# A change to a kernel

A Trainium2 kernel in raw Bass. Each change is traced through the code before it is run; then its result is given, and at the end why.

## The inputs

From the reference program:

~~~python
D_MODEL = 1024
BATCH = 1
SEQ = 256
DEPTH = 1
CHUNK = 64
ATT_HEADS = 8
HEAD_DIM = 64
ATT_WIDTH = ATT_HEADS * HEAD_DIM
LRU_WIDTH = D_MODEL - ATT_WIDTH
LRU_BLOCKS = 8
LRU_BLOCK_DIM = LRU_WIDTH // LRU_BLOCKS
CONV_WIDTH = 4
LRU_C = 8.0
Q_BLOCK = 128
N_GROUPS = 4
EXPERTS_PER_GROUP = 8
TOP_K_INNER = 2
D_EXPERT = 256
RMS_EPS = 1e-6
IN_SIZES = (ATT_WIDTH, ATT_WIDTH, ATT_WIDTH, ATT_HEADS, LRU_WIDTH, LRU_WIDTH)
IN_COLS = sum(IN_SIZES)
DEPTH_2 = 4
N_MIXERS = 3
D_FF = 2816
NORM_EPS = 1e-6
HALF_STEP = 0.5
ML_HEADS = 4
ML_DQK = D_MODEL // 8
ML_DV = D_MODEL // 4
ML_CHUNK = 64
ML_CONV = 4
ML_GATE_CAP = 15.0
ML_IN = 2 * ML_HEADS * ML_DQK + 2 * ML_HEADS * ML_DV + 2 * ML_HEADS
RW_HEAD = 64
RW_HEADS = D_MODEL // RW_HEAD
RW_LORA_W = 64
RW_LORA_A = 64
RW_LORA_G = 128
RW_LN_EPS = 64e-5
RT_HEADS = 4
RT_DK = D_MODEL // RT_HEADS
RT_DV = 2 * RT_DK
RT_CHUNK = 128
RT_ROPE_BASE = 10000.0
RT_IN = 2 * RT_HEADS * RT_DK + 2 * RT_HEADS * RT_DV
F32 = jnp.float32
def setup_inputs(seed=0):
    out = dict(first_inputs(seed))
    for name, value in second_inputs(seed + 1).items():
        if name != "x":
            out[name + "_2"] = value
    return out
def setup_inputs(seed=0):
    import zlib
    import numpy as np
    out = dict(_drawn_inputs(seed))
    spreads = {}
    factors = {'b_a': 8.0, 'b_x': 4.278, 'b_group': 2.821}
    for name, (base, spread) in spreads.items():
        noise = np.random.default_rng([zlib.crc32(name.encode()), seed]).standard_normal(out[name].shape)
        drawn = base * np.exp(spread * noise) if base else spread * noise
        out[name] = jnp.asarray(drawn.astype(out[name].dtype))
    for name, factor in factors.items():
        out[name] = (out[name] * factor).astype(out[name].dtype)
    return out
~~~

## The kernel

This version passes the check below. Parts that the changes do not touch are left out, as marked.

~~~python
from contextlib import ExitStack
import concourse.bass as bass
import numpy as np
from concourse import mybir
F32, F32R, I32 = mybir.dt.float32, mybir.dt.float32r, mybir.dt.int32
ACT, ALU = mybir.ActivationFunctionType, mybir.AluOpType
AX = mybir.AxisListType.X
P, T, D = 128, 256, 1024
KT, TT = D // P, T // P
RING, BANKS = 3, 4
PW = 256
EPS = 1e-6
# ... lines 13 to 16 left out
GROUPS, PER_GROUP = 4, 8
EXPERTS = GROUPS * PER_GROUP
# ... lines 19 to 22 left out
RW_HEADS, RW_N, RW_CHUNK = 16, 64, 64
# ... lines 24 to 31 left out
VEC_TILES = -(-VEC_ROWS // P)
# ... lines 33 to 90 left out
        self.hidden = 0
        self.end = "load"
# ... lines 93 to 99 left out
        if self.end in ("plain", "norm"):
# ... lines 101 to 106 left out
        self.end = "ready"
# ... lines 108 to 111 left out
    def ends(self, kind, times=1.0, home=0):
        self.end, self.times, self.late, self.home = kind, times, [self.p - 2, self.p - 1], home
# ... lines 114 to 121 left out
def block_kernel(nc, d, out, consts, decays):
    ctx = ExitStack()
    with ctx:
        def sem(name):
            return ctx.enter_context(nc.semaphore(name))
# ... lines 127 to 133 left out
        X = sb("X", [P, TT, D])
        act_at = top[0]
        act_both = sb("act_both", [P, KT, 2 * T], F32R)
        act_hi, act_lo = act_both[:, :, 0:T], act_both[:, :, T:2 * T]
        mix_hi = sb("mix_hi", [P, KT, T], F32R)
        mix_lo = sb("mix_lo", [P, KT, T], F32R)
        raw = sb("raw", [P, RING, KT * PW])
        w_hi = sb("w_hi", [P, RING, KT * PW], F32R)
        w_lo = sb("w_lo", [P, RING, KT * PW], F32R)
        gain_offset = [top[0]]
        gain = sb("gain", [P, D])
        vecs = sb("vecs", [P, VEC_TILES * P])
# ... lines 146 to 159 left out
        scratch = sb("scratch", [P, TT, D])
        silu_out = sb("silu_out", [P, 2, 2 * T])
        gated = sb("gated", [P, 2, 2 * T])
# ... lines 163 to 179 left out
        bank = [ctx.enter_context(nc.psum_tensor(f"bank{i}", [P, 512], F32)) for i in range(BANKS)]
        acc = [ctx.enter_context(nc.psum_tensor(f"acc{i}", [P, 512], F32)) for i in range(BANKS)]
        raw_loaded = [sem(f"raw_loaded{i}") for i in range(RING)]
        hi_made = sem("hi_made")
        lo_made = sem("lo_made")
        tensor_done = sem("tensor_done")
        evacuated = [sem(f"evacuated{i}") for i in range(BANKS)]
# ... lines 187 to 206 left out
        hi_done = sem("hi_done")
        hidden_ready = sem("hidden_ready")
        weighted = sem("weighted")
# ... lines 210 to 225 left out
        def C(name, rows=P):
            a, n = CON[name]
            return con[0:rows, a:a + n]
# ... lines 229 to 231 left out
        ident = C("ident")
# ... lines 233 to 239 left out
        def col_view(slot, cols=PW, rows=P):
            return raw[0:rows, slot, 0:KT * cols].rearrange("p (k c) -> p k c", c=cols)
        def row_view(slot, rows=P, tiles=2):
            return raw[0:rows, slot, 0:tiles * D].rearrange("p (k c) -> p k c", c=D)
        def act_split(act, slot, loads, used, size=KT * PW, rows=P):
# ... lines 245 to 248 left out
        def dve_split(dve, p, slot, size=KT * PW, rows=P):
# ... lines 250 to 263 left out
        def pe_result_free(pe, n):
            if n >= BANKS:
                pe.wait_ge(evacuated[n % BANKS], n // BANKS)
        def wait_evacuated(eng, n):
            eng.wait_ge(evacuated[n % BANKS], n // BANKS + 1)
        def split_product(pe, dst, l_hi, l_lo, r_hi, r_lo, start, stop):
            pe.matmul(dst, l_hi, r_hi, start=start, stop=False)
            pe.matmul(dst, l_hi, r_lo, start=False, stop=False)
            return pe.matmul(dst, l_lo, r_hi, start=False, stop=stop)
        def pe_columns_T(pe, b, slot, hi=act_hi, lo=act_lo, wait=None):
# ... lines 274 to 282 left out
            def product(k, low):
                w = slice(k * PW + m * P, k * PW + m * P + P)
                if low:
                    return pe.matmul(bank[b][:, 0:T], w_lo[:, slot, w], act_hi[:, k, :], start=False, stop=False)
                return pe.matmul(bank[b][:, :], w_hi[:, slot, w], act_both[:, k, :], start=k == 0, stop=k == KT - 1)
# ... lines 288 to 292 left out
        def pe_columns_tok(pe, b, slot, hi=act_hi, lo=act_lo):
# ... lines 294 to 299 left out
        def pe_narrow_half(pe, n, t, a, cols, wait=None):
# ... lines 301 to 313 left out
        def pe_rows(pe, slot, k0, start, hi=mix_hi, lo=mix_lo):
            for k in range(2):
                for t in range(TT):
                    for half in range(2):
                        w, tok = slice(k * D + half * 512, k * D + half * 512 + 512), slice(t * P, t * P + P)
                        last = split_product(pe, acc[2 * t + half][:, :], hi[:, k0 + k, tok], lo[:, k0 + k, tok],
                                             w_hi[:, slot, w], w_lo[:, slot, w], start and k == 0, False)
            return last
# ... lines 322 to 345 left out
        def pe_project(pe, c, panels, columns, first=0, **more):
# ... lines 347 to 358 left out
        def act_high(act, c, t, scale, dst=act_hi):
# ... lines 360 to 624 left out
            def turn():
                pe_turn(pe, c, 0, quarter=4 * c.x, n=n)
# ... lines 627 to 813 left out
            def product(un, h, i):
                dve.wait_ge(silu_ready, 2 * i + (c.silus + un))
                for m in range(2):
                    half_sum(un, h, 1, m, i)
                    cols = slice(m * T, m * T + T)
                    dve.tensor_tensor(gated[:, h, cols], silu_out[:, h, cols], gated[:, h, cols],
                                      ALU.mult).then_inc(product_made, 1)
# ... lines 821 to 868 left out
        for name, (first, rows) in VEC.items():
# ... lines 870 to 931 left out
        A_PANELS = [("v", 0), ("v", 1), ("rec", 0), ("rec", 1), ("gate", 0), ("gate", 1), ("q", 0), ("k", 0), ("q", 1), ("k", 1)]
        A_PAN = {key: j for j, key in enumerate(A_PANELS)}
        A_OUT = [2, 3, 0, 1]
        MOE_PANEL = len(A_PANELS) + len(A_OUT)
# ... lines 936 to 974 left out
        def pool_att(pool, c):
# ... lines 976 to 990 left out
            for m, w in ((a_bd, d["w_a"]), (x_bd, d["w_x"])):
                for h in range(2):
                    src = w[0].rearrange("(t h) i j -> h i t j", h=2)[h]
# ... lines 994 to 1003 left out
        def pe_att(pe, c):
# ... lines 1005 to 1010 left out
            def result(*key):
                pe_result_free(pe, N[key])
                return bank[N[key] % BANKS]
# ... lines 1014 to 1032 left out
            def turn(h):
                b = result("turn", h)
                att_dve.wait(pe, ("probs", h))
                for j3, src in enumerate((T, 0, P)):
                    last = pe.transpose(b[:, j3 * P:j3 * P + P], probs[:, h % 4, src:src + P], ident)
                done(last)
            def values(pair):
# ... lines 1040 to 1100 left out
        def act_att(act, c):
# ... lines 1102 to 1108 left out
            def got(*key):
                act.wait_ge(tensor_done, E[key])
                return bank[N[key] % BANKS]
            def read(last, *key):
                last.then_inc(evacuated[N[key] % BANKS], 1)
# ... lines 1114 to 1128 left out
            def ahead(x, j):
                q = c.p + A_PAN[x, j] + RING
                act_split(act, q % RING, loads(q), E[x, j])
# ... lines 1132 to 1144 left out
                    act.wait_ge(tensor_done, E["turn", h - 4])
# ... lines 1146 to 1151 left out
                    act.wait_ge(tensor_done, E["values", (h - 4) // 2])
# ... lines 1153 to 1220 left out
        def dve_att(dve, c):
            own = own_dve
            def first_split(p):
                if p == 0:
                    dve.wait_ge(mix_turned, 1)
                    dve.tensor_copy(vecs[:, 0:MIX_ROWS], acc[3][:, 0:MIX_ROWS]).then_inc(mix_ready, 1)
# ... lines 1227 to 1230 left out
            def read(last, *key):
                last.then_inc(evacuated[N[key] % BANKS], 1)
            def ahead(x, j):
                q = c.p + A_PAN[x, j] + RING
                dve_split(dve, q, q % RING)
# ... lines 1236 to 1269 left out
                read(dve.tensor_tensor(mix_lo[:, pair, :], bank[N["values", pair] % BANKS][:, 0:T],
                                       mix_hi[:, pair, :].bitcast(F32), ALU.subtract), "values", pair)
            att_dve.done(dve.memset(rec_in[:, :, 0:3], 0.0), "padded")
            dve.wait_ge(f_high, 1)
            dve.tensor_tensor(f_lo[:, :, :], f_w[:, :, :], f_hi[:, :, :].bitcast(F32), ALU.subtract).then_inc(f_low, 1)
            dve.wait_ge(vec_turned, 1)
            dve.tensor_copy(vecs[:, MIX_ROWS:], acc[0][:, MIX_ROWS:VEC_TILES * P]).then_inc(vec_ready, 1)
# ... lines 1277 to 1301 left out
            dve.tensor_tensor(narrow_lo[:, :, :], narrow[:, :, :], narrow_hi[:, :, :].bitcast(F32),
                              ALU.subtract).then_inc(narrow_low, 1)
# ... lines 1304 to 1345 left out
            dve_split(dve, c.p + 13, (c.p + 13) % RING)
            low(3)
# ... lines 1348 to 1354 stand in the diff
            "moe", ("share", [P, PER_GROUP, T]), ("xhi", [P, 3, KT * P], F32R), ("xlo", [P, 3, KT * P], F32R),
            ("back", [P, 3, T], F32R), ("slot", [P, 3, TT, P]), ("take", [P, 3, TT, P]),
# ... lines 1357 to 1365 left out
        take_made, slot_made = sem("take_made"), sem("slot_made")
        gathered_hi = sem("gathered_hi")
# ... lines 1368 to 1396 stand in the diff
            c.ends("plain")
            c.late = [c.p - 2, c.p - 1]
        def moe_slab(p):
            at = (p - MOE_PANEL) % RAW_RING
            spare = {0: 1, RAW_RING - 1: 0}.get(at)
# ... lines 1402 to 1410 stand in the diff
            flat = {"G": d["w_gate"][0].rearrange("g e (k p) c -> (g e) p k c", p=P),
                    "U": d["w_up"][0].rearrange("g e (k p) c -> (g e) p k c", p=P),
                    "D": d["w_down"][0].rearrange("g e (k p) c -> (g e) p k c", p=P)}
            sp.wait_ge(lo_made, MOE_PANEL)
            sp.wait_ge(order_known, 1)
            first = [sp.value_load(g_id[0:1, r:r + 1], min_val=0, max_val=GROUPS - 1) * PER_GROUP for r in range(GROUPS)]
            for (kind, u), p in MOE_PAN.items():
# ... lines 1418 to 1429 stand in the diff
                pe_turn(pe, c, t)
# ... lines 1431 to 1437 left out
            c.norm()
# ... lines 1439 to 1451 stand in the diff
            pe.wait_ge(groups_known, 1)
            pe.matmul(b[:, 0:4], C("tri"), onehot[:, 0, :], start=True, stop=True)
            pe.matmul(b[:, 4:8], C("ones"), onehot[:, 0, :], start=True, stop=False)
            pe.matmul(b[:, 4:8], C("tri"), onehot[:, 1, :], start=False, stop=True)
# ... lines 1456 to 1462 stand in the diff
                for j, r in enumerate(ranks):
# ... lines 1464 to 1467 left out
            for j in range(4):
                b = result("share", j)
                for h in range(2):
                    e = 2 * j + h
                    for t in range(TT):
                        last = pe.matmul(b[:, h * T + t * P:h * T + t * P + P], combine[:, t, e:e + 1].to_broadcast([P, P]),
                                         ident, start=True, stop=True)
                last.then_inc(tensor_done, 1)
            b = result("weight")
            for r in range(3):
                for t in range(TT):
# ... lines 1479 to 1566 stand in the diff
            def split(p, used):
                m = p - MOE_PANEL
# ... lines 1569 to 1572 left out
                act.wait_ge(tensor_done, used)
# ... lines 1574 to 1591 stand in the diff
                               b[:, 0:(ranks[1] - ranks[0]) * T], ACT.Copy).then_inc(evacuated[N["back", i] % BANKS], 1)
            split(MOE_PANEL, c.e)
            for j in range(4):
                b = got("share", j)
                act.activation(share[:, 2 * j:2 * j + 2, :].rearrange("p a t -> p (a t)"), b[:, :],
# ... lines 1597 to 1650 stand in the diff
                    a = a.unsqueeze(len(a.shape))
                return a.to_broadcast([P, *shape])
# ... lines 1653 to 1657 left out
            def got(*key):
                dve.wait_ge(tensor_done, E[key])
                return bank[N[key] % BANKS] if key in N else None
            def read(last, *key):
                last.then_inc(evacuated[N[key] % BANKS], 1)
            def split(p):
# ... lines 1664 to 1667 left out
                dve.tensor_tensor(w_lo[:, p % RING, :], moe_slab(p), w_hi[:, p % RING, :].bitcast(F32),
                                  ALU.subtract).then_inc(lo_made, 1)
# ... lines 1670 to 1685 stand in the diff
                 "logits")
# ... lines 1687 to 1698 left out
            dve.tensor_tensor(e_all[:, :, :], inner[:, :, :], over(small[:, 2, :], TT, 8),
                              ALU.subtract).then_inc(router, 1)
# ... lines 1701 to 1718 left out
            own(dve.tensor_reduce(t_pos[:, :], t_cum[:, :, :], AX, ALU.add))
# ... lines 1720 to 1728 stand in the diff
            own(dve.tensor_reduce(small[:, 3, :], g_exp[:, :, :], AX, ALU.add))
# ... lines 1730 to 1740 left out
            for t in range(TT):
                last = dve.tensor_tensor(combine[:, t, :].rearrange("p (g e) -> p g e", g=GROUPS),
                                         over(t_rank[:, t, :], GROUPS, 8),
                                         w8[:, t, :].unsqueeze(1).to_broadcast([P, GROUPS, 8]), ALU.mult)
                if t == 0:
# ... lines 1746 to 1752 stand in the diff
            split(MOE_PANEL + 1)
            split(MOE_PANEL + 2)
# ... lines 1755 to 1821 stand in the diff
            c.crossed()
# ... lines 1823 to 1826 left out
        def pe_final(pe, c):
            p, n, quarter = c.p, c.n, c.quarter
            first, second = ((w_hi[:, q % RING, :], w_lo[:, q % RING, :]) for q in (p, p + 1))
# ... lines 1830 to 1832 left out
            pe.wait_ge(lo_made, p + 1)
            pe_half(pe, n % BANKS, first, 0, after_norm(pe, c, 0))
            pe_turn(pe, c, 1, quarter=quarter)
            pe_half(pe, n % BANKS, first, 1, after_norm(pe, c, 1)).then_inc(tensor_done, 1)
            pe_result_free(pe, n + 1)
            pe.wait_ge(lo_made, p + 2)
# ... lines 1839 to 1843 left out
        def pool_final(pool, c):
            pool_load_gain(pool, c, d["final_norm"])
            g0 = norm_col(0, 0)
            pool.tensor_tensor(first_gain[:, :], V("final", 0, KT), vecs[:, g0:g0 + KT], ALU.mult).then_inc(first_gain_made, 1)
# ... lines 1848 to 1859 left out
        def act_final(act, c):
# ... lines 1861 to 1864 left out
            def x_sum(first, t):
                act.wait_ge(x_quarter, first + 2 * t + 1)
# ... lines 1867 to 1877 left out
        def dve_final(dve, c):
# ... lines 1879 to 1886 left out
            def x_sum(first, t):
                dve.wait_ge(x_quarter, first + 2 * t + 2)
# ... lines 1889 to 1991 left out
        def pe_ml(pe, c, r):
            pe_cross_halves(pe, c, ML_HOME)
            N, E = ml_places(c)
            def result(*key):
                pe_result_free(pe, N[key])
                return bank[N[key] % BANKS]
# ... lines 1998 to 2077 left out
        def act_ml(act, c, r):
            act_cross(act, c, norm_col(3 * r, 2), home=ML_HOME)
            N, E = ml_places(c)
            def got(*key):
                act.wait_ge(tensor_done, E[key])
                return bank[N[key] % BANKS] if key in N else acc[key[1]]
            def read(last, *key):
                last.then_inc(evacuated[N[key] % BANKS], 1)
            def ahead(x, j):
                q = c.p + ML_PAN[x, j] + RING
                act_split(act, q % RING, loads(q), E[x, j])
# ... lines 2089 to 2162 left out
        def dve_ml(dve, c, r):
# ... lines 2164 to 2168 left out
            def got(*key):
                dve.wait_ge(tensor_done, E[key])
                return bank[N[key] % BANKS] if key in N else acc[key[1]]
            def read(last, *key):
                last.then_inc(evacuated[N[key] % BANKS], 1)
            def ahead(x, j):
                q = c.p + ML_PAN[x, j] + RING
                dve_split(dve, q, q % RING)
            def conv(j):
                wait_evacuated(dve, N["q", j])
                for tap in range(4):
                    for k in (2 * j, 2 * j + 1):
                        src, w = ml_in[:, k, tap:tap + T], V("ml_conv", (4 * r + tap) * 8 + k)
# ... lines 2182 to 2269 left out
        def pool_ml(pool, c, r):
# ... lines 2271 to 2274 left out
            flat = lambda a: a[:, :, :].rearrange("p t h -> p (t h)")
# ... lines 2276 to 2322 left out
            def result(*key):
                pe_result_free(pe, N[key])
                return bank[N[key] % BANKS]
# ... lines 2326 to 2457 left out
            def ahead(x, j):
                q = c.p + RT_PAN[x, j] + RING
                dve_split(dve, q, q % RING)
# ... lines 2461 to 2505 left out
                    dve.wait_ge(tensor_done, E["turn", h - 2, 1])
# ... lines 2507 to 2513 left out
                    dve.wait_ge(tensor_done, E["turn", h, i])
# ... lines 2515 to 2869 left out
            def got(*key):
                act.wait_ge(tensor_done, E[key])
                return bank[N[key] % BANKS]
            def read(last, *key):
                last.then_inc(evacuated[N[key] % BANKS], 1)
# ... lines 2875 to 2882 left out
            def ahead(p, used):
                if p == RW_PAN["l1"]:
                    act.wait_ge(rw_extra, 32)
                elif p == RW_PAN["l2"]:
                    act.wait_ge(rw_extra2, 32)
                q = p0 + p
                act_split(act, q % RING, loads(q), used)
# ... lines 2890 to 3031 left out
            def got(*key):
                dve.wait_ge(tensor_done, E[key])
                return bank[N[key] % BANKS]
            def read(last, *key):
                last.then_inc(evacuated[N[key] % BANKS], 1)
# ... lines 3037 to 3054 left out
            def ahead(p):
                dve_split(dve, p0 + p, (p0 + p) % RING)
# ... lines 3057 to 3162 left out
                dve.wait_ge(tensor_done, E["T", ch])
# ... lines 3164 to 3190 left out
                    read(dve.tensor_tensor(yt, yt, x[:, :], ALU.add), "X", ch, l)
# ... lines 3192 to 3223 left out
                read(dve.tensor_tensor(y, eight(b[:, k0 * L:k1 * L]), rw_g[:, k0:k1, tok], ALU.mult), "turn", *part)
# ... lines 3225 to 3398 left out
~~~

## The check

Each version is built for the chip and then run in the instruction-level simulator with its race detector on. The run must end, and the outputs must be finite and agree with the reference within bounds. A version can fail by a data race, a semaphore race, a deadlock, NaN or inf, wrong values, a read of memory that it has not written, or a refusal by the build. The simulator fills memory that was never written with NaN and refuses most reads of bytes that still belong to an earlier tile.

## Change 1, to the kernel above

~~~diff
--- before.py
+++ after.py
@@ -1348,7 +1348,6 @@
             att_moved(c)
         RAW_MORE = 2
         RAW_RING = RING + RAW_MORE
-        DENSE = PER_GROUP
         (share, moe_xhi, moe_xlo, moe_back, moe_slot, moe_take, moe_raw, logits, onehot, pick, picked, inner, e_all, w8,
          combine, g_exp, small, g_key, g_above, g_rank, g_place, g_prod, g_id, t_prod, t_rank, t_pos, t_cum, t_slot,
          weight) = layout(
@@ -1368,29 +1367,37 @@
         product_ready = sem("product_ready")
         out_hi, out_lo = sem("out_hi"), sem("out_lo")
         moe_loaded = [sem(f"moe_loaded{i}") for i in range(RAW_RING)]
+        EXEC = [(r, e) for e in range(PER_GROUP) for r in (0, 3)] + [(r, e) for r in (1, 2) for e in range(PER_GROUP)]
+        SPARSE = (3, 1, 2)
+        HALF = P // 2
         MOE_PAN = {}
-        for u in range(EXPERTS):
-            for key in [("G", u), ("U", u)] + [("D", u - 1)] * (u > 0):
+        for i in range(EXPERTS):
+            for key in [("G", i)] + [("D", i - 2)] * (i > 1) + [("U", i)]:
                 MOE_PAN[key] = MOE_PANEL + len(MOE_PAN)
-        MOE_PAN["D", EXPERTS - 1] = MOE_PANEL + len(MOE_PAN)
-        GATHERS = [(r, half) for r in (1, 2, 3) for half in range(2)]
+        for i in (EXPERTS - 2, EXPERTS - 1):
+            MOE_PAN["D", i] = MOE_PANEL + len(MOE_PAN)
+        GATHERS = [(r, half) for r in SPARSE for half in range(2)]
         MOE_ORDER = [("logits",), ("count",)] + [("gather", *g) for g in GATHERS[:2]]
         MOE_ORDER += [("back", 0), ("back", 1)] + [("share", j) for j in range(4)] + [("weight",)]
-        MOE_GATHER = {}
-        for u in range(EXPERTS + 1):
-            if u < EXPERTS:
-                MOE_ORDER += [("G", u)] + [("T", u - 1)] * (u > DENSE) + [("U", u)]
-            if 0 < u < EXPERTS:
-                MOE_ORDER += [("D0", u - 1)] * (u > DENSE)
-                MOE_ORDER += [("T", u)] * (u == EXPERTS - 1)
-                MOE_ORDER += [("D", u - 1)]
-            if 1 <= u <= 4:
-                MOE_GATHER[u] = GATHERS[1 + u]
-                MOE_ORDER += [("gather", *GATHERS[1 + u])]
-        MOE_ORDER += [("D0", EXPERTS - 1), ("D", EXPERTS - 1), ("end",)]
+        MOE_SETUP = len(MOE_ORDER)
+        MOE_GATHER = {2 + 2 * j: g for j, g in enumerate(GATHERS[2:])}
+        MOE_USE, uses = {}, 0
+        for i, (r, e) in enumerate(EXEC):
+            MOE_ORDER += [("G", i)] + [("T", i - 1)] * (i > 0 and EXEC[i - 1][0] > 0)
+            MOE_ORDER += ([("D0", i - 2)] * (EXEC[i - 2][0] > 0) + [("D", i - 2)]) * (i > 1)
+            gathers = [("gather", *MOE_GATHER[i])] if i in MOE_GATHER else []
+            MOE_ORDER += [("U", i)] + gathers
+            for key in [("G", i), ("U", i)] + gathers:
+                uses += not (r and key == ("U", i))
+                MOE_USE[key] = uses - 1
+        MOE_ORDER += [("D0", EXPERTS - 2), ("T", EXPERTS - 1), ("D", EXPERTS - 2), ("D0", EXPERTS - 1), ("D", EXPERTS - 1), ("end",)]
         MOE_DONE = {k: j for j, k in enumerate(MOE_ORDER)}
-        MOE_RES = {k: j for j, k in enumerate(k for k in MOE_ORDER if k[0] not in ("D", "D0", "T", "end")
-                                              and not (k[0] in "GU" and k[1] >= DENSE))}
+        MOE_RES = {k: j for j, k in enumerate(MOE_ORDER[:MOE_SETUP])}
+        MOE_NTH = {i: sum(1 for x in EXEC[:i + 1] if x[0]) for i in range(EXPERTS)}
+        LAST_OF = {r: max(i for i, x in enumerate(EXEC) if x[0] == r) for r in SPARSE}
+        part_free = [sem(f"part_free{i}") for i in range(2)]
+        low_copied, rows_summed = sem("low_copied"), sem("rows_summed")
+        low_rows, row_sums = scratch[0:HALF, 0, 0:512], scratch[0:HALF, 0, 512:1024]
         def moe_moved(c):
             c.p += 3 * EXPERTS; c.n += len(MOE_RES); c.e += len(MOE_ORDER)
             c.hi += EXPERTS; c.hidden += EXPERTS
@@ -1402,9 +1409,9 @@
             if spare is not None:
                 return moe_raw[:, spare, :]
             return raw[:, (MOE_PANEL + 3 * EXPERTS + at - 1) % RING, :]
-        def moe_out_banks(N):
-            last = [bank[N[k, DENSE - j] % BANKS] for j in (2, 1) for k in "GU"]
-            return last[0:2], last[2:4]
+        def moe_banks(c):
+            n = c.n + len(MOE_RES)
+            return [bank[(n + j) % BANKS] for j in range(2)], [bank[(n + j) % BANKS] for j in (2, 3)]
         def moe_places(c):
             return ({k: c.n + j for k, j in MOE_RES.items()}, {k: c.e + j + 1 for k, j in MOE_DONE.items()})
         def sp_moe(sp, c):
@@ -1418,12 +1425,13 @@
                 at = (p - MOE_PANEL) % RAW_RING
                 if p >= MOE_PANEL + RAW_RING:
                     sp.wait_ge(lo_made, p - (RAW_RING - 1))
-                src = flat[kind][bass.ds(first[u // PER_GROUP] + u % PER_GROUP, 1)].rearrange("a p k c -> p (a k) c")
+                r, e = EXEC[u]
+                src = flat[kind][bass.ds(first[r] + e, 1)].rearrange("a p k c -> p (a k) c")
                 dst = moe_slab(p).rearrange("p (k c) -> p k c", c=D if kind == "D" else PW)
                 sp.dma_start(dst, src).then_inc(moe_loaded[at], 16)
         def pe_moe(pe, c):
             N, E = moe_places(c)
-            part, outs = moe_out_banks(N)
+            parts, outs = moe_banks(c)
             hidden0 = c.hidden
             pe.wait_ge(narrow_low, 1)
             for t in range(TT):
@@ -1439,13 +1447,22 @@
             def result(*key):
                 pe_result_free(pe, N[key])
                 return bank[N[key] % BANKS]
-            def gather(r, half):
-                b = result("gather", r, half)
-                pe.wait_ge(take_made, r)
+            def part(*key):
+                return parts[MOE_USE[key] % 2]
+            def part_ready(*key):
+                use = MOE_USE[key]
+                if use < 2:
+                    pe_result_free(pe, c.n + use)
+                else:
+                    pe.wait_ge(part_free[use % 2], use // 2)
+                return part(*key)
+            def gather(r, half, b):
+                cols = HALF if r == 3 else P
+                pe.wait_ge(take_made, SPARSE.index(r) + 1)
                 for k in range(4):
                     for t in range(TT):
                         col = (4 * half + k) * P
-                        last = pe.matmul(b[:, k * P:k * P + P], X[:, t, col:col + P], moe_take[:, r - 1, t, :],
+                        last = pe.matmul(b[:, k * cols:k * cols + cols], X[:, t, col:col + P], moe_take[:, r - 1, t, 0:cols],
                                          start=t == 0, stop=t == 1)
                 last.then_inc(tensor_done, 1)
             b = result("count")
@@ -1456,7 +1473,7 @@
             pe.matmul(b[:, 8:12], C("ones"), onehot[:, 0, :], start=True, stop=False)
             pe.matmul(b[:, 8:12], C("ones"), onehot[:, 1, :], start=False, stop=True).then_inc(tensor_done, 1)
             for g in GATHERS[:2]:
-                gather(*g)
+                gather(*g, result("gather", *g))
             pe.wait_ge(slot_made, 1)
             for i, ranks in enumerate(((0, 1), (2,))):
                 b = result("back", i)
@@ -1479,88 +1496,106 @@
                     last = pe.matmul(b[:, 8 * r:8 * r + 8], moe_slot[:, r, t, :], combine[:, t, 8 * r + 8:8 * r + 16],
                                      start=t == 0, stop=t == 1)
             last.then_inc(tensor_done, 1)
-            def columns(kind, u):
-                p = MOE_PAN[kind, u]
+            c.n += len(MOE_RES)
+            def columns(kind, i):
+                p, r = MOE_PAN[kind, i], EXEC[i][0]
                 slot = p % RING
                 pe.wait_ge(lo_made, p + 1)
-                if u < DENSE:
-                    pe_columns_T(pe, N[kind, u] % BANKS, slot).then_inc(tensor_done, 1)
-                    return
-                r, dst = u // PER_GROUP - 1, part[u % 2][:, PW * (kind == "U"):PW * (kind == "U") + PW]
-                for k in range(KT):
-                    w, x = slice(k * PW, k * PW + PW), slice(k * P, k * P + P)
-                    last = split_product(pe, dst, moe_xhi[:, r, x], moe_xlo[:, r, x], w_hi[:, slot, w], w_lo[:, slot, w],
-                                         k == 0, k == KT - 1)
+                if r == 0 or kind == "G":
+                    part_ready(kind, i)
+                b = part(kind, i)
+                if r == 0:
+                    for m in range(2):
+                        for k in range(KT):
+                            w = slice(k * PW + m * P, k * PW + m * P + P)
+                            last = split_product(pe, b[:, m * T:m * T + T], w_hi[:, slot, w], w_lo[:, slot, w],
+                                                 act_hi[:, k, :], act_lo[:, k, :], k == 0, k == KT - 1)
+                else:
+                    dst = b[:, PW * (kind == "U"):PW * (kind == "U") + PW]
+                    for k in range(KT):
+                        w, x = slice(k * PW, k * PW + PW), slice(k * P, k * P + P)
+                        if r == 3:
+                            pe.matmul(dst, moe_xhi[:, 2, x], w_hi[:, slot, w], start=k == 0, stop=False)
+                            last = pe.matmul(dst, moe_xhi[:, 2, x], w_lo[:, slot, w], start=False, stop=k == KT - 1)
+                        else:
+                            last = split_product(pe, dst, moe_xhi[:, r - 1, x], moe_xlo[:, r - 1, x], w_hi[:, slot, w],
+                                                 w_lo[:, slot, w], k == 0, k == KT - 1)
                 last.then_inc(tensor_done, 1)
-            def turn(u):
-                pe.wait_ge(product_ready, u - DENSE + 1)
+            def turn(i):
+                rows = HALF if EXEC[i][0] == 3 else P
+                pe.wait_ge(product_ready, MOE_NTH[i])
                 for m in range(2):
-                    last = pe.transpose(part[u % 2][:, m * P:m * P + P], gated[:, u % 2, m * P:m * P + P], ident)
+                    last = pe.transpose(part("G", i)[:, m * rows:m * rows + rows], gated[0:rows, i % 2, m * P:m * P + P],
+                                        ident[0:rows, 0:rows])
                 last.then_inc(tensor_done, 1)
-            def half_rows(u, half):
-                p, e, r = MOE_PAN["D", u], u % PER_GROUP, u // PER_GROUP
-                slot = p % RING
+            def rows_ready(i):
+                pe.wait_ge(lo_made, MOE_PAN["D", i] + 1)
+                pe.wait_ge(hidden_ready, hidden0 + i + 1)
+            def half_rows(i, half):
+                r, e = EXEC[i]
+                slot = MOE_PAN["D", i] % RING
                 if half == 0:
-                    pe.wait_ge(lo_made, p + 1)
-                    pe.wait_ge(hidden_ready, hidden0 + u + 1)
-                    if e == 0 and r > 1:
-                        pe.wait_ge(out_lo, 2 * (r - 1))
+                    rows_ready(i)
+                    if e == 0:
+                        s = SPARSE.index(r)
+                        if s:
+                            pe.wait_ge(out_lo, 2 * s)
+                        else:
+                            pe_result_free(pe, c.n + 2)
+                            pe_result_free(pe, c.n + 3)
                 for k in range(2):
-                    w, x = slice(k * D + half * 512, k * D + half * 512 + 512), 2 * (u % 2) + k
-                    last = split_product(pe, outs[half][:, :], mix_hi[:, x, 0:P], mix_lo[:, x, 0:P], w_hi[:, slot, w],
-                                         w_lo[:, slot, w], e == 0 and k == 0, e == PER_GROUP - 1 and k == 1)
+                    w, x = slice(k * D + half * 512, k * D + half * 512 + 512), 2 * (i % 4) + k
+                    start, stop = e == 0 and k == 0, e == PER_GROUP - 1 and k == 1
+                    if r == 3:
+                        pe.matmul(outs[half][:, :], mix_hi[:, x, 0:P], w_hi[:, slot, w], start=start, stop=False)
+                        last = pe.matmul(outs[half][:, :], mix_hi[:, x, 0:P], w_lo[:, slot, w], start=False, stop=stop)
+                    else:
+                        last = split_product(pe, outs[half][:, :], mix_hi[:, x, 0:P], mix_lo[:, x, 0:P], w_hi[:, slot, w],
+                                             w_lo[:, slot, w], start, stop)
                 last.then_inc(tensor_done, 1)
-            def rows(u):
-                p = MOE_PAN["D", u]
-                pe.wait_ge(lo_made, p + 1)
-                pe.wait_ge(hidden_ready, hidden0 + u + 1)
-                pe_rows(pe, p % RING, 2 * (u % 2), u == 0).then_inc(tensor_done, 1)
-            def scatter(r):
+            def rows(i):
+                if EXEC[i][0]:
+                    half_rows(i, 0)
+                    half_rows(i, 1)
+                else:
+                    rows_ready(i)
+                    pe_rows(pe, MOE_PAN["D", i] % RING, 2 * (i % 4), i == 0).then_inc(tensor_done, 1)
+            def scatter(s):
+                r, last_one = SPARSE[s], s == 2
                 for t in range(TT):
                     for half in range(2):
                         if t == 0:
-                            pe.wait_ge(out_lo, 2 * (r - 1) + half + 1)
+                            pe.wait_ge(out_lo, 2 * s + half + 1)
                         to, cols = moe_back[:, r - 1, t * P:t * P + P], slice(half * 512, half * 512 + 512)
                         pe.matmul(acc[2 * t + half][:, :], to, moe_xhi[:, r - 1, cols], start=False, stop=False)
-                        last = pe.matmul(acc[2 * t + half][:, :], to, moe_xlo[:, r - 1, cols], start=False, stop=r == 3)
-                        if r == 3:
+                        last = pe.matmul(acc[2 * t + half][:, :], to, moe_xlo[:, r - 1, cols], start=False, stop=last_one)
+                        if last_one:
                             last.then_inc(tensor_done if t == half == 1 else acc_done, 1)
-            for u in range(EXPERTS):
-                if u < DENSE:
-                    pe_result_free(pe, N["G", u])
-                elif u == DENSE:
-                    wait_evacuated(pe, N["G", DENSE - 2])
-                elif u == DENSE + 1:
-                    wait_evacuated(pe, N["U", DENSE - 2])
-                columns("G", u)
-                if u > DENSE:
-                    turn(u - 1)
-                if u < DENSE:
-                    pe_result_free(pe, N["U", u])
-                columns("U", u)
-                if u > DENSE + 1 and u % PER_GROUP == 1:
-                    scatter(u // PER_GROUP - 1)
-                if 1 <= u <= DENSE:
-                    rows(u - 1)
-                elif u > DENSE:
-                    if u == DENSE + 1:
-                        for kind in "GU":
-                            wait_evacuated(pe, N[kind, DENSE - 1])
-                    half_rows(u - 1, 0)
-                    if u == EXPERTS - 1:
-                        turn(u)
-                    half_rows(u - 1, 1)
-                if u in MOE_GATHER:
-                    gather(*MOE_GATHER[u])
+            for i in range(EXPERTS):
+                columns("G", i)
+                if i and EXEC[i - 1][0]:
+                    turn(i - 1)
+                if i > 1:
+                    rows(i - 2)
+                columns("U", i)
+                for s, r in enumerate(SPARSE):
+                    if i == LAST_OF[r] + 3:
+                        scatter(s)
+                if i in MOE_GATHER:
+                    gather(*MOE_GATHER[i], part_ready("gather", *MOE_GATHER[i]))
+            half_rows(EXPERTS - 2, 0)
+            turn(EXPERTS - 1)
+            half_rows(EXPERTS - 2, 1)
             half_rows(EXPERTS - 1, 0)
             half_rows(EXPERTS - 1, 1)
-            scatter(3)
+            scatter(2)
+            c.n -= len(MOE_RES)
             moe_moved(c)
         def act_moe(act, c):
             g = VEC["ffn_norm"][0]
             act_cross(act, c, g)
             N, E = moe_places(c)
-            part, outs = moe_out_banks(N)
+            parts, outs = moe_banks(c)
             def got(*key):
                 act.wait_ge(tensor_done, E[key])
                 return bank[N[key] % BANKS] if key in N else None
@@ -1574,18 +1609,21 @@
                 act.activation(w_hi[:, p % RING, :], moe_slab(p), ACT.Copy).then_inc(hi_made, 1)
             def ahead(kind, u):
                 split(MOE_PAN[kind, u] + RING, E[kind, u])
-            def gather(r, half):
-                b = got("gather", r, half)
+            def part(*key):
+                return parts[MOE_USE[key] % 2]
+            def gather(r, half, b):
+                act.wait_ge(tensor_done, E["gather", r, half])
+                cols = HALF if r == 3 else P
                 for j in range(4):
                     k = 4 * half + j
-                    last = act.activation(moe_xhi[:, r - 1, k * P:k * P + P], b[:, j * P:j * P + P], ACT.Copy,
+                    last = act.activation(moe_xhi[:, r - 1, k * P:k * P + cols], b[:, j * cols:j * cols + cols], ACT.Copy,
                                           scale=vecs[:, g + k:g + k + 1])
                 last.then_inc(gathered_hi, 1)
             act.wait_ge(router, 1)
             own_act(act.activation(g_exp[:, :, :], g_exp[:, :, :], ACT.Exp))
             act.activation(e_all[:, :, :], e_all[:, :, :], ACT.Exp).then_inc(router, 1)
             for r, half in GATHERS[:2]:
-                gather(r, half)
+                gather(r, half, bank[N["gather", r, half] % BANKS])
             for i, ranks in enumerate(((0, 2), (2, 3))):
                 b = got("back", i)
                 act.activation(moe_back[:, ranks[0]:ranks[1], :].rearrange("p a t -> p (a t)"),
@@ -1597,54 +1635,55 @@
                                ACT.Copy).then_inc(evacuated[N["share", j] % BANKS], 1)
             split(MOE_PANEL + 1, c.e)
             split(MOE_PANEL + 2, c.e)
-            def hidden_hi(u):
-                h = u % 2
-                if u < DENSE:
-                    wait_evacuated(act, N["U", u])
-                    act.activation(mix_hi[:, 2 * h:2 * h + 2, :].rearrange("p a b -> p (a b)"), gated[:, h, :],
-                                   ACT.Copy).then_inc(hi_done, 1)
-                else:
-                    got("T", u)
-                    act.activation(mix_hi[:, 2 * h:2 * h + 2, 0:P], part[h][:, 0:2 * P].rearrange("p (a b) -> p a b", a=2),
-                                   ACT.Copy).then_inc(hi_done, 1)
-            def outputs(u):
-                r = u // PER_GROUP - 1
+            def hidden_hi(i):
+                r, h, x = EXEC[i][0], i % 2, slice(2 * (i % 4), 2 * (i % 4) + 2)
+                if r == 0:
+                    act.wait_ge(dense_made, EXEC[i][1] + 1)
+                    act.activation(mix_hi[:, x, :].rearrange("p a b -> p (a b)"), gated[:, h, :], ACT.Copy).then_inc(hi_done, 1)
+                    return
+                act.wait_ge(tensor_done, E["T", i])
+                rows = HALF if r == 3 else P
+                act.activation(mix_hi[:, x, 0:rows], part("G", i)[:, 0:2 * rows].rearrange("p (a b) -> p a b", a=2),
+                               ACT.Copy).then_inc(hi_done, 1)
+            def outputs(i):
+                r = EXEC[i][0]
                 for half, kind in enumerate(("D0", "D")):
-                    got(kind, u)
-                    act.activation(moe_xhi[:, r, half * 512:half * 512 + 512], outs[half][:, :],
+                    act.wait_ge(tensor_done, E[kind, i])
+                    act.activation(moe_xhi[:, r - 1, half * 512:half * 512 + 512], outs[half][:, :],
                                    ACT.Copy).then_inc(out_hi, 1)
-            for u in range(DENSE):
-                b = got("G", u)
-                act.activation(silu_out[:, u % 2, :], b[:, :], ACT.Silu).then_inc(evacuated[N["G", u] % BANKS], 1)
-                ahead("G", u)
-                ahead("U", u)
-                hidden_hi(u)
-                if u:
-                    ahead("D", u - 1)
-                if u in MOE_GATHER:
-                    gather(*MOE_GATHER[u])
-            for u in range(DENSE, EXPERTS):
-                if u > DENSE:
-                    hidden_hi(u - 1)
-                ahead("G", u)
-                got("U", u)
-                act.activation(silu_out[:, u % 2, 0:PW], part[u % 2][:, 0:PW], ACT.Silu).then_inc(silu_made, 1)
-                if u < EXPERTS - 1:
-                    ahead("U", u)
-                    if u > DENSE and u % PER_GROUP == 0:
-                        outputs(u - 1)
-                    ahead("D", u - 1)
+            for i, (r, e) in enumerate(EXEC):
+                if r == 0:
+                    act.wait_ge(tensor_done, E["G", i])
+                    act.activation(silu_out[:, i % 2, :], part("G", i)[:, :], ACT.Silu).then_inc(part_free[MOE_USE["G", i] % 2], 1)
+                if i:
+                    hidden_hi(i - 1)
+                ahead("G", i)
+                if i > 1:
+                    ahead("D", i - 2)
+                    if i - 2 in LAST_OF.values():
+                        outputs(i - 2)
+                if r:
+                    act.wait_ge(tensor_done, E["U", i])
+                    src = part("G", i)[:, 0:PW]
+                    if r == 3:
+                        act.activation(low_rows, part("G", i)[HALF:P, :], ACT.Copy).then_inc(low_copied, 1)
+                        act.wait_ge(rows_summed, e + 1)
+                        src = row_sums[:, 0:PW]
+                    rows = HALF if r == 3 else P
+                    act.activation(silu_out[0:rows, i % 2, 0:PW], src, ACT.Silu).then_inc(silu_made, 1)
+                ahead("U", i)
+                if i in MOE_GATHER:
+                    gather(*MOE_GATHER[i], part("gather", *MOE_GATHER[i]))
             hidden_hi(EXPERTS - 1)
-            ahead("U", EXPERTS - 1)
             outputs(EXPERTS - 1)
             moe_moved(c)
-        silu_made = sem("silu_made")
+        silu_made, dense_made = sem("silu_made"), sem("dense_made")
         def dve_moe(dve, c):
             own = own_dve
             g = VEC["ffn_norm"][0]
             dve_cross(dve, c, g)
             N, E = moe_places(c)
-            part, outs = moe_out_banks(N)
+            parts, outs = moe_banks(c)
             hi0 = c.hi
             def over(a, *shape):
                 for _ in range(len(shape) + 1 - len(a.shape)):
@@ -1670,16 +1709,19 @@
             def ahead(kind, u):
                 split(MOE_PAN[kind, u] + RING)
             gathered = [0]
-            def gather(r, half):
-                b = bank[N["gather", r, half] % BANKS]
+            def part(*key):
+                return parts[MOE_USE[key] % 2]
+            def gather(r, half, b):
                 gathered[0] += 1
                 dve.wait_ge(gathered_hi, gathered[0])
+                cols = HALF if r == 3 else P
                 for j in range(4):
                     k = 4 * half + j
-                    x = slice(k * P, k * P + P)
-                    last = dve.scalar_tensor_tensor(moe_xlo[:, r - 1, x], b[:, j * P:j * P + P], vecs[:, g + k:g + k + 1],
+                    x = slice(k * P, k * P + cols)
+                    to = moe_xhi[:, r - 1, k * P + HALF:k * P + P] if r == 3 else moe_xlo[:, r - 1, x]
+                    last = dve.scalar_tensor_tensor(to, b[:, j * cols:j * cols + cols], vecs[:, g + k:g + k + 1],
                                                     moe_xhi[:, r - 1, x].bitcast(F32), ALU.mult, ALU.subtract)
-                read(last, "gather", r, half)
+                return last
             b = got("logits")
             rows = bias[:, 0:36].unsqueeze(1).to_broadcast([P, TT, 36])
             read(dve.tensor_tensor(logits[:, :, :], b[:, 0:72].rearrange("p (t c) -> p t c", t=TT), rows, ALU.add),
@@ -1720,9 +1762,10 @@
             dve.tensor_tensor(t_slot[:, :, :], t_rank[:, :, :], over(t_pos[:, :], TT, GROUPS),
                               ALU.mult).then_inc(slots_known, 1)
             dve.wait_ge(slots_known, 1)
-            for r in range(3):
+            for r in SPARSE:
+                cols = HALF if r == 3 else P
                 for t in range(TT):
-                    last = dve.tensor_scalar(moe_take[:, r, t, :], C("slot"), t_slot[:, t, r + 1:r + 2],
+                    last = dve.tensor_scalar(moe_take[:, r - 1, t, 0:cols], C("slot")[:, 0:cols], t_slot[:, t, r:r + 1],
                                              rstd[:, 2 + t:3 + t], ALU.is_equal, ALU.mult)
                 last.then_inc(take_made, 1)
             dve.wait_ge(router, 2)
@@ -1746,7 +1789,7 @@
                     own(last)
             last.then_inc(router, 1)
             for r, half in GATHERS[:2]:
-                gather(r, half)
+                read(gather(r, half, bank[N["gather", r, half] % BANKS]), "gather", r, half)
             split(MOE_PANEL)
             b = got("weight")
             read(dve.tensor_copy(weight[:, :, :].rearrange("p r e -> p (r e)"), b[:, 0:24]), "weight")
@@ -1755,67 +1798,75 @@
             wait_evacuated(dve, N["weight",])
             for j in range(4):
                 wait_evacuated(dve, N["share", j])
-            def product(u):
-                h = u % 2
-                if u < DENSE:
-                    wait_evacuated(dve, N["G", u])
-                    b = got("U", u)
+            def product(i):
+                (r, e), h = EXEC[i], i % 2
+                if r == 0:
+                    use = MOE_USE["G", i]
+                    dve.wait_ge(part_free[use % 2], use // 2 + 1)
                     s = silu_out[:, h, :].rearrange("p (a b) -> p a b", b=T)
-                    dve.tensor_tensor(s, s, share[:, u, :].unsqueeze(1).to_broadcast([P, 2, T]),
+                    dve.tensor_tensor(s, s, share[:, e, :].unsqueeze(1).to_broadcast([P, 2, T]),
                                       ALU.mult).then_inc(weighted, 1)
-                    dve.wait_ge(weighted, u + 1)
-                    read(dve.tensor_tensor(gated[:, h, :], silu_out[:, h, :], b[:, :], ALU.mult), "U", u)
-                else:
-                    r, e = u // PER_GROUP - 1, u % PER_GROUP
-                    dve.wait_ge(silu_made, u - DENSE + 1)
-                    dve.scalar_tensor_tensor(gated[:, h, 0:PW], silu_out[:, h, 0:PW], weight[:, r, e:e + 1],
-                                             part[h][:, PW:2 * PW], ALU.mult, ALU.mult).then_inc(product_ready, 1)
-            def hidden_lo(u):
-                h = u % 2
-                dve.wait_ge(hi_done, hi0 + u + 1)
-                if u < DENSE:
-                    dve.tensor_tensor(mix_lo[:, 2 * h:2 * h + 2, :].rearrange("p a b -> p (a b)"), gated[:, h, :],
-                                      mix_hi[:, 2 * h:2 * h + 2, :].rearrange("p a b -> p (a b)").bitcast(F32),
+                    dve.wait_ge(weighted, e + 1)
+                    dve.wait_ge(tensor_done, E["U", i])
+                    dve.tensor_tensor(gated[:, h, :], silu_out[:, h, :], part("U", i)[:, :], ALU.mult).then_inc(dense_made, 1)
+                    dve.wait_ge(dense_made, e + 1)
+                    dve.nop().then_inc(part_free[MOE_USE["U", i] % 2], 1)
+                    return
+                up, rows = part("U", i)[:, PW:2 * PW], P
+                if r == 3:
+                    dve.wait_ge(low_copied, e + 1)
+                    dve.tensor_tensor(row_sums, part("G", i)[0:HALF, :], low_rows, ALU.add).then_inc(rows_summed, 1)
+                    dve.wait_ge(rows_summed, e + 1)
+                    up, rows = row_sums[:, PW:2 * PW], HALF
+                dve.wait_ge(silu_made, MOE_NTH[i])
+                dve.scalar_tensor_tensor(gated[0:rows, h, 0:PW], silu_out[0:rows, h, 0:PW], weight[0:rows, r - 1, e:e + 1],
+                                         up, ALU.mult, ALU.mult).then_inc(product_ready, 1)
+            def hidden_lo(i):
+                r, h, x = EXEC[i][0], i % 2, slice(2 * (i % 4), 2 * (i % 4) + 2)
+                dve.wait_ge(hi_done, hi0 + i + 1)
+                if r == 0:
+                    dve.tensor_tensor(mix_lo[:, x, :].rearrange("p a b -> p (a b)"), gated[:, h, :],
+                                      mix_hi[:, x, :].rearrange("p a b -> p (a b)").bitcast(F32),
                                       ALU.subtract).then_inc(hidden_ready, 1)
-                else:
-                    dve.tensor_tensor(mix_lo[:, 2 * h:2 * h + 2, 0:P], part[h][:, 0:2 * P].rearrange("p (a b) -> p a b", a=2),
-                                      mix_hi[:, 2 * h:2 * h + 2, 0:P].bitcast(F32), ALU.subtract).then_inc(hidden_ready, 1)
-            def outputs(u):
-                r = u // PER_GROUP - 1
+                    return
+                rows = HALF if r == 3 else P
+                to = mix_hi[:, x, HALF:P] if r == 3 else mix_lo[:, x, 0:P]
+                dve.tensor_tensor(to, part("G", i)[:, 0:2 * rows].rearrange("p (a b) -> p a b", a=2),
+                                  mix_hi[:, x, 0:rows].bitcast(F32), ALU.subtract).then_inc(hidden_ready, 1)
+                dve.wait_ge(hidden_ready, c.hidden + i + 1)
+                dve.nop().then_inc(part_free[MOE_USE["G", i] % 2], 1)
+            def outputs(i):
+                r = EXEC[i][0]
                 for half in range(2):
                     cols = slice(half * 512, half * 512 + 512)
-                    dve.wait_ge(out_hi, 2 * r + half + 1)
-                    dve.tensor_tensor(moe_xlo[:, r, cols], outs[half][:, :], moe_xhi[:, r, cols].bitcast(F32),
+                    dve.wait_ge(out_hi, 2 * SPARSE.index(r) + half + 1)
+                    dve.tensor_tensor(moe_xlo[:, r - 1, cols], outs[half][:, :], moe_xhi[:, r - 1, cols].bitcast(F32),
                                       ALU.subtract).then_inc(out_lo, 1)
-            for u in range(DENSE):
-                ahead("G", u)
-                product(u)
-                ahead("U", u)
-                hidden_lo(u)
-                if u:
-                    ahead("D", u - 1)
-                if u in MOE_GATHER:
-                    gather(*MOE_GATHER[u])
-            for u in range(DENSE, EXPERTS):
-                if u > DENSE:
-                    hidden_lo(u - 1)
-                ahead("G", u)
-                product(u)
-                if u < EXPERTS - 1:
-                    ahead("U", u)
-                    if u > DENSE and u % PER_GROUP == 0:
-                        outputs(u - 1)
-                    ahead("D", u - 1)
+            for i in range(EXPERTS):
+                if i:
+                    hidden_lo(i - 1)
+                ahead("G", i)
+                if i > 1:
+                    ahead("D", i - 2)
+                    if i - 2 in LAST_OF.values():
+                        outputs(i - 2)
+                product(i)
+                ahead("U", i)
+                if i in MOE_GATHER:
+                    gather(*MOE_GATHER[i], part("gather", *MOE_GATHER[i])).then_inc(part_free[MOE_USE["gather", *MOE_GATHER[i]] % 2], 1)
             hidden_lo(EXPERTS - 1)
-            ahead("U", EXPERTS - 1)
             outputs(EXPERTS - 1)
             moe_moved(c)
         def pool_moe(pool, c):
             pool_cross(pool, c)
             pool.wait_ge(slots_known, 1)
-            for r in range(3):
+            for r in range(2):
                 for t in range(TT):
-                    last = pool.tensor_scalar(moe_slot[:, r, t, :], C("slot"), t_slot[:, t, r + 1:r + 2], None, ALU.is_equal)
+                    pool.tensor_scalar(moe_slot[:, r, t, :], C("slot"), t_slot[:, t, r + 1:r + 2], None, ALU.is_equal)
+            for t in range(TT):
+                for j in range(2):
+                    last = pool.tensor_scalar(moe_slot[:, 2, t, j * HALF:j * HALF + HALF], C("slot")[:, 0:HALF],
+                                              t_slot[:, t, 3:4], None, ALU.is_equal)
             last.then_inc(slot_made, 1)
             moe_moved(c)
         def final_crossed(c):
~~~

### Trace

1. Hunks in diff order, no judgement.
   - `DENSE` is removed.
   - `EXEC` interleaves ranks 0 and 3, then ranks 1 and 2. Panel order, `MOE_ORDER`, `MOE_RES`, `MOE_USE`, `MOE_NTH` and `LAST_OF` are rebuilt. Semaphores `part_free[2]`, `low_copied` and `rows_summed` are new, and `low_rows` and `row_sums` are views of `scratch`.
   - `moe_banks` names two part banks and two out banks. `sp_moe` indexes by `EXEC`.
   - PE: `part_ready`, 64-column gathers for rank 3, inline dense columns, `turn`, `half_rows`, `rows` and `scatter`.
   - ACT: `gather`, `hidden_hi`, `outputs`, main loop. `dense_made` is new.
   - DVE: `gather`, `moe_take`, `product`, `hidden_lo`, `outputs`, main loop.
   - Pool: `moe_slot` rank 3 is written twice, 64 wide.

2. Bank numbering. `MOE_RES` is now the setup list: logits, count, 2 gathers, 2 backs, 4 shares, weight = 11. It was 11 + 16 dense results + 4 gathers = 31. The difference of 20 is 0 mod 4, so later stages keep their banks. PE adds 11 to `c.n` before the loop and takes it off before `moe_moved`. The parts are banks n and n+1 with n = c.n+11, and `pe_result_free(pe, c.n + use)` waits for the setup readers of exactly those. The outs wait on n+2 and n+3 at the first `half_rows`.

3. `MOE_USE` by hand. i=0: G0, U1. i=1 (rank 3): G and U both 2. i=2: G3, U4, gather 5. i=3: 6. i=4: G7, U8, gather 9. i=8: G15, U16, gather 17. i=9: 18. i=10: G19, U20. i=11: 21. i=12: G22, U23. i=13: 24. i=14: G25, U26. i=15: 27. i=16: 28. Each use is released once: dense G by ACT's silu, dense U by a DVE nop, sparse by `hidden_lo`, gather by DVE.

4. Does PE ever wait for a release that needs later PE work? G(1), use 2, waits for silu(0). G(2), use 3, waits for product(0). U(2), use 4, waits for `hidden_lo(1)`, which needs T(1), issued just before. The gather at i=2, use 5, needs silu(2), and G(4) needs that gather's release. U(12), use 23, needs `hidden_lo(11)`, after T(11). G(17), use 29, needs `hidden_lo(15)`, reached at DVE i=16. G(18), use 30, needs `hidden_lo(16)`, reached at DVE i=17. Every release comes from earlier PE work.

5. Weight panels: G0 U0 G1 U1 G2 D0 U2 G3 D1 U3. Three are split ahead. `ahead(G0)` makes U1, `ahead(U0)` G2, `ahead(G1)` D0, `ahead(U1)` U2; from i=2, G makes G(i+1), D(i-2) makes D(i-1) and U makes U(i+1). At the end G31 is panel 91, D29 92, U31 93, D30 94 and D31 95. `ahead("G",31)` makes 94, D29 makes 95 and U31 makes 96, the next stage's first. The order of `lo_made` stays monotonic.

6. `tensor_done` order. PE issues G, T(i-1), D0/D(i-2), U, gather, as in `MOE_ORDER`. The tail is D0 30, T31, D30, D0 31, D31, end, as listed. PE matmuls complete in program order by the Trainium skill's TensorE page, so the counts name the right results.

7. Do the nop releases fire too early? The PSUM page warns that a nop increment only follows dispatch. Here `dve.wait_ge(dense_made, e + 1)` and `dve.wait_ge(hidden_ready, c.hidden + i + 1)` stand in front, and each wait is met by the reading instruction's own completion. The ACT and DVE increments of one `part_free` are separated by PE's wait for the earlier use and by `tensor_done`, so no wait can be met by the wrong one.

8. Rank 3 arithmetic. With 256 tokens in four groups the smallest has at most 64, so 64 slots suffice if ranks order by size, which the earlier dense rank 0 and 128-slot ranks imply. `moe_xhi[:, 2, k*P:+64]` holds high and the next 64 columns low. The stationary operand gives output rows 0-63 from high and 64-127 from low, each times `w_hi + w_lo`. DVE adds the rows. The second layer does likewise with `mix_hi[:, x, HALF:P]`. The out rows stay separate, and the doubled `moe_slot` makes `moe_back` send both halves to the token. `weight[0:64]` has the right values. Columns 64-127 of rank 3's `moe_take` stay unwritten, but every read uses `0:cols`.

9. Rank 3 banks and shared rows. ACT copies `part[HALF:P]`; DVE reads the lower rows only after `low_copied`, so no collision arises. Is `low_rows` overwritten early? ACT already waited `rows_summed` e before the next copy. `row_sums` is rewritten by DVE after `silu_made` of the previous rank 3 expert, so ACT's read is over. `tensor_tensor` has one PSUM input, and the SBUF inputs of the following product all start at partition 0.

10. Transpose. `gated[0:64, 128 columns]` with `ident[0:64, 0:64]` gives [128, 64] at `m*rows`. For ranks 1 and 2 it overwrites columns 0:256 and product has already read U, since `turn` waits `product_ready`. `MOE_NTH` is 1 at i=1, 8 at i=15, 9 at i=16 and 24 at i=31, matching the increments.

11. Two-deep buffers. `gated[i%2]`: product(i) follows `hidden_lo(i-1)`, whose `hi_done` comes after ACT's handling of i-2, including T(i-2). `silu_out[i%2]`: ACT did `hidden_hi(i-2)` before iteration i, after product(i-2). `mix_hi` reaches index 7 of 8, and expert i-4's rows finished before ACT's `ahead("D", i-4)` returned.

12. PSUM bits. G's group in a sparse part bank ends before U's start clears the bank's bits; dense halves are sequential too. Out banks start only at e=0, k=0. `acc` is started by `rows(0)` at i=2, last dense rows run at i=16, and `scatter(0)` runs at i=18 with `start=False`. `scatter(1)` runs at 26 and `scatter(2)` at the end. `half_rows(16,0)` waits `out_lo` 2, made at DVE i=17 before product(17).

13. Reuse of `moe_xhi[:, 2]` for outputs: ACT writes it after D0 15, later than all rank 3 columns. Rank 1 and 2 gathers finish at i=8, before i=16. `take_made` counts 1, 2, 3 follow `SPARSE` on both sides. The next stage touches the parts only after `scatter(2)` waited `out_lo` 6, which follows every part read.

14. `scratch` is borrowed by ACT and DVE. Its norm writers, the sums on ACT and DVE, precede the turns on PE and logits, which `tensor_done` covers. Whether the left-out `layout` overlays `scratch` is not shown. The semaphore total with the additions is not shown either.

15. Weighing. No printed line yields a fault. The riskiest new access is the shared part bank released by a nop; `dve.wait_ge(hidden_ready, c.hidden + i + 1)` closes it. Next is `low_rows` in `scratch`, closed by `rows_summed` within the loop. The forecast is a pass, with remaining doubt in the unseen layout and `scratch` users.

Verdict before the run: it passes the check (chance of passing: 77 in 100).

### Result

The version passed the check. It also gave the right result on a Trainium2 chip.

## Why change 1 passed

A near version deadlocked:

~~~text
DeadlockException: Deadlock detected!
simulate(): machine quiescent with 43 timeline(s) still parked — deadlock:
  core 0 I-10162: parked on SemWait { wait: SyncWait { sync_type: semaphore, id: 176, ant_name: Some("part_free1"), wait_mode: sem_ge_imm, wait_value: Some(3), wait_reg: None }, receive_overhead_ns: 29 }
  core 0 I-101
~~~

From that version to this one:

~~~diff
--- before.py
+++ after.py
@@ -1381,5 +1381,5 @@
         MOE_ORDER += [("back", 0), ("back", 1)] + [("share", j) for j in range(4)] + [("weight",)]
         MOE_SETUP = len(MOE_ORDER)
-        MOE_GATHER = {3 + 2 * j: g for j, g in enumerate(GATHERS[2:])}
+        MOE_GATHER = {2 + 2 * j: g for j, g in enumerate(GATHERS[2:])}
         MOE_USE, uses = {}, 0
         for i, (r, e) in enumerate(EXEC):
~~~

The riskiest place is the order of uses on the two part banks. A sparse expert's G bank is released by `hidden_lo(i)`, which needs `turn(i)`, and PE issues that turn only after `columns("G", i + 1)`. G(i+1) must therefore not land on G(i)'s bank.

`MOE_GATHER = {2 + 2 * j: ...}` puts each in-loop gather after a dense expert, so no use falls between G(i) of a sparse expert and G(i+1). G(3) is use 6 and G(4) is use 7. G(4) waits for `part_free[1]` at 3, supplied by uses 1, 3 and 5. Use 5 is the gather at i=2.

The near version starts at 3. G(3) becomes use 5, the gather at i=3 use 6 and G(4) use 7. `part_ready` again asks `part_free[1]` for 7 // 2 = 3, but the third release is now G(3)'s, behind `turn(3)`, which PE issues after G(4). The message shows exactly `part_free1` waited at 3. It names no engine, so the instruction is likely PE's wait before G(4).

The rule comes from the code: an in-order PE stream must not wait for a release that needs its own later instruction.

The trace in hindsight. Step 4 decided it. It asks whether PE waits for a release that needs later PE work, and its recounted cases hold: G(4) is use 7 and needs the release of gather use 5. It did not state the general condition, that no gather may follow a sparse expert, but the use table of step 3 shows it.

The numbers recount: 11 setup results, panels 91 to 95, `MOE_NTH` 1, 8, 9 and 24, scatters at 18 and 26.

Steps 8 and 14 rest partly on left-out lines: the ranking by size, the `layout` placement, the earlier readers of `scratch` and the semaphore total. The passing check settles that these stop neither the build nor the simulated run, and the chip run gave the right result.

To carry over. When two PSUM banks alternate by a use counter and a bank's release depends on a later PE instruction, list the uses in PE issue order. Check that no inserted use puts the next wait on a bank whose release PE has yet to enable.
